# A change to a kernel

A Trainium2 kernel in Tile. Each change is traced through the code before it is run; then its result is given, and at the end why.

## The inputs

From the reference program:

~~~python
D_MODEL = 1024
BATCH = 1
SEQ = 128
DEPTH = 2
DEC_BATCH = 1
DEC_SEQ = 1024
PAST_LEN = 128
GRID_W = 64
MLA_HEADS = 8
Q_LORA = 256
KV_LORA = 128
QK_NOPE = 64
QK_ROPE = 32
V_HEAD = 64
QK_HEAD = QK_NOPE + QK_ROPE
MLA_W = MLA_HEADS * V_HEAD
CONV_W = 256
CONV_GROUPS = 4
RET_HEADS = 4
RET_DK = 64
RET_DV = 64
RET_W = RET_HEADS * RET_DV
RET_CHUNK = 128
MIX_W = MLA_W + CONV_W + RET_W
IN_COLS = Q_LORA + KV_LORA + QK_ROPE + 3 * CONV_W + 2 * RET_HEADS * RET_DK + 2 * RET_W
FFN_HIDDEN = ((8 * D_MODEL // 3 + 255) // 256) * 256
Q_BLOCK = 128
ROPE_THETA = 10000.0
EPS = 1e-6
kernel_name = "hybrid_mla_conv_retention_dit_step"
_drawn_inputs = setup_inputs
def setup_inputs(seed: int = 0) -> dict:
    key = jax.random.key(seed)
    ks = jax.random.split(key, 25)
    f32 = jnp.float32
    def nrm(k, shape, scale=1.0):
        return jax.random.normal(k, shape, f32) * scale
    def gain(k, shape):
        return 1.0 + 0.05 * jax.random.normal(k, shape, f32)
    p = 1.0 - jnp.power(2.0, -5.0 - jnp.arange(RET_HEADS, dtype=f32))
    decay_logit = jnp.log(p) - jnp.log1p(-p)
    return {
        "x_prompt": nrm(ks[0], (BATCH, SEQ, D_MODEL)),
        "x_sample": nrm(ks[1], (DEC_BATCH, DEC_SEQ, D_MODEL)),
        "cache_ckv": nrm(ks[2], (DEC_BATCH, DEPTH, PAST_LEN, KV_LORA)),
        "cache_kpe": nrm(ks[3], (DEC_BATCH, DEPTH, PAST_LEN, QK_ROPE)),
        "state_ret": nrm(ks[4], (DEC_BATCH, DEPTH, 2, RET_HEADS, RET_DK, RET_DV), 0.1),
        "c": nrm(ks[5], (DEC_BATCH, D_MODEL)),
        "c_ctx": nrm(ks[6], (D_MODEL,)),
        "ada_w": nrm(ks[7], (DEPTH, D_MODEL, 6 * D_MODEL), 0.3 * D_MODEL ** -0.5),
        "ada_b": nrm(ks[8], (DEPTH, 6 * D_MODEL), 0.01),
        "norm1_g": gain(ks[9], (DEPTH, D_MODEL)),
        "norm2_g": gain(ks[10], (DEPTH, D_MODEL)),
        "w_in": nrm(ks[11], (DEPTH, D_MODEL, IN_COLS), D_MODEL ** -0.5),
        "q_norm_g": gain(ks[12], (DEPTH, Q_LORA)),
        "kv_norm_g": gain(ks[13], (DEPTH, KV_LORA)),
        "w_q_up": nrm(ks[14], (DEPTH, Q_LORA, MLA_HEADS * QK_HEAD), Q_LORA ** -0.5),
        "w_kv_up": nrm(ks[15], (DEPTH, KV_LORA, MLA_HEADS * (QK_NOPE + V_HEAD)), KV_LORA ** -0.5),
        "q_head_norm_g": gain(ks[16], (DEPTH, QK_HEAD)),
        "k_head_norm_g": gain(ks[17], (DEPTH, QK_HEAD)),
        "conv_w": nrm(ks[18], (DEPTH, 3, CONV_W), 3 ** -0.5),
        "ret_decay_fwd": decay_logit[None, :] + nrm(ks[19], (DEPTH, RET_HEADS), 0.1),
        "ret_decay_bwd": decay_logit[None, :] + nrm(ks[20], (DEPTH, RET_HEADS), 0.1),
        "w_o": nrm(ks[21], (DEPTH, MIX_W, D_MODEL), MIX_W ** -0.5),
        "w_ffn_gate": nrm(ks[22], (DEPTH, D_MODEL, FFN_HIDDEN), D_MODEL ** -0.5),
        "w_ffn_up": nrm(ks[23], (DEPTH, D_MODEL, FFN_HIDDEN), D_MODEL ** -0.5),
        "w_ffn_down": nrm(ks[24], (DEPTH, FFN_HIDDEN, D_MODEL), FFN_HIDDEN ** -0.5),
    }
def setup_inputs(seed=0):
    import zlib
    import numpy as np
    out = dict(_drawn_inputs(seed))
    spreads = {}
    factors = {'cache_ckv': 8.0,
     'cache_kpe': 8.0,
     'state_ret': 8.0,
     'norm2_g': 4.689,
     'q_norm_g': 8.0,
     'q_head_norm_g': 8.0,
     'k_head_norm_g': 8.0}
    for name, (base, spread) in spreads.items():
        noise = np.random.default_rng([zlib.crc32(name.encode()), seed]).standard_normal(out[name].shape)
        drawn = base * np.exp(spread * noise) if base else spread * noise
        out[name] = __import__('jax').numpy.asarray(drawn.astype(out[name].dtype))
    for name, factor in factors.items():
        out[name] = (out[name] * factor).astype(out[name].dtype)
    return out
~~~

## The kernel

This version passes the check below. Parts that the changes do not touch are left out, as marked.

~~~python
from contextlib import ExitStack
import concourse.bass as bass
import concourse.tile as tile
from concourse import mybir
from concourse._compat import with_exitstack
F32 = mybir.dt.float32
F32R = mybir.dt.float32r
AF = mybir.ActivationFunctionType
ALU = mybir.AluOpType
AX = mybir.AxisListType
P = 128
L = 2
KD = 8
T = 1152
CH = 384
ORDER = (1, 2, 0)
HW = 288
HORDER = (1, 0)
NTT = 9
NH = 8
HID = 22
NP = HID // 2
DOWN = ((2, 3, 4, 5, 6), (7, 8, 9, 10, 11), (12, 13, 14, 15), (16, 17, 18, 19, 20), (21, 0, 1))
CORD = (2, 1, 0)
EPS = 1e-6
SCALE = 96.0 ** -0.5
NS, NW = 32, 12
IN_FM = ["rk0", "rk1", "rq0", "rq1", "rg0", "rg1", "q0", "q1", "kv",
         "gc0", "xi0", "gb0", "gc1", "xi1", "gb1"]
MAGIC = 0x5F3759DF
CT, CM, CB, RX = 0.7, 1.4, 0.7, 0.5
RA, RB, LEAD = 1.3, 1.0, 14
def segs(c):
    if c == 0:
        return [(0, 128, 0), (128, 384, 1)]
    return [(c * CH, (c + 1) * CH, 1)]
def span(c):
    return (c * CH, CH) if isinstance(c, int) else c
def subs(w):
    return [min(o, w - P) for o in range(0, w, P)]
COLS = [[[(0, 64, 0, 0), (128, 352, 64, 1)], [(64, 128, 0, 0), (352, 576, 64, 1)]],
        [[(576, 864, 0, 1)], [(864, 1152, 0, 1)]]]
NSP = [[(0, 352), (352, 224)], [(576, 288), (864, 288)]]
class Net:
    def __init__(self, ctx, tc, a, o):
        self.tc, self.nc, self.a, self.o = tc, tc.nc, a, o
        pool = lambda n, **k: ctx.enter_context(tc.tile_pool(name=n, **k))
        self.cp = pool("const", bufs=1)
        self.sp = pool("slots", bufs=NS)
        self.wp = pool("weights", bufs=2)
        self.tp = pool("temps", bufs=8)
        self.mp = pool("small", bufs=2)
        self.pm = pool("ps_mm", bufs=3, space=bass.MemoryType.PSUM)
        self.px = pool("ps_ax", bufs=5, space=bass.MemoryType.PSUM)
        self.n = 0
        self.after = None
        self.fin = None
        self.ready = []
    def _nm(self, s):
        self.n += 1
        return f"{s}_{self.n}"
    def S(self, name, shape=(P, T), dt=F32):
        return self.sp.tile(list(shape), dt, tag="S", name=self._nm(name))
    def Tt(self, name, shape=(P, CH), dt=F32):
        return self.tp.tile(list(shape), dt, tag="T", name=self._nm(name))
    def sm(self, name, shape, dt=F32, bufs=2):
        return self.mp.tile(list(shape), dt, tag=name, name=self._nm(name), bufs=bufs)
    def C(self, name, shape, dt=F32):
        return self.cp.tile(list(shape), dt, tag=name, name=self._nm(name))
    def mm(self, shape=(P, CH)):
        return self.pm.tile(list(shape), F32, tag="mm", name=self._nm("mm"))
    def ax(self, shape=(P, 512)):
        return self.px.tile(list(shape), F32, tag="ax", name=self._nm("ax"))
    def order(self):
        q = []
        for l in range(L):
            q += [("in", l, i) for i in range(len(IN_FM))]
            q += [("woa", l, m) for m in range(8)] + [("wob", l, j) for j in range(2)]
            q += [("wo", l, m) for m in range(8)]
            q += [("dn", l, g, m) for g in list(range(len(DOWN))) + [len(DOWN) - 1] for m in range(KD)]
        self.queue = q
        self.qpos = 0
    def wsrc(self, key):
        a = self.a
        k, l = key[0], key[1]
        if k == "in":
            return a["w_in_fm"][l, key[2]], 1024
        if k == "woa":
            return a["w_o"][l, key[2]][:, :768], 768
        if k == "wo":
            return a["w_o"][l, key[2]], 1024
        if k == "wob":
            return a["w_ob"][l, key[2]], 1024
        if k == "dn":
            n = len(DOWN[key[2]]) * P
            c = sum(map(len, DOWN[:key[2]])) * KD * P + key[3] * n
            return a["w_down"][l, :, c:c + n], n
        raise KeyError(key)
    def prep_next(self):
        if self.qpos >= len(self.queue):
            return
        key = self.queue[self.qpos]
        self.qpos += 1
        got = self.split(*self.wsrc(key))
        self.ready.append((key, got))
    def Wv(self, shape):
        n = 1
        for i in shape[1:]:
            n *= i
        names = "abc"[:len(shape) - 1]
        t = self.W()[:, :n]
        return t.rearrange(f"p ({' '.join(names)}) -> p {' '.join(names)}", **dict(zip(names[1:], shape[2:])))
    def split(self, src, n):
        raw = self.W()[:, :n]
        self.load(raw, src)
        if n <= 512:
            w = self.W(F32R)
            return self.hilo(raw, w[:, :n], w[:, 512:512 + n])
        return self.hilo(raw, self.W(F32R)[:, :n], self.W(F32R)[:, :n])
    def prep_unit(self, l, name, p, W):
        V = self.nc.vector
        t = lambda: self.Tt("r", (P, 512))
        a1, b1, a2, b2 = (t() for _ in range(4))
        for j, r in enumerate(((a1, b1), (a2, b2))):
            for i in range(2):
                self.load(r[i], self.a["w_" + name][l, 2 * p + j][:, 512 * i:512 * i + 512])
        yield
        def op(n, raw):
            w = self.W(F32R)
            W[n] = self.hilo(raw, w[:, 0:512], w[:, 512:1024])
        op("A11", a1)
        yield
        op("A12", b1)
        yield
        op("A22", b2)
        V.tensor_tensor(b2, a2, b2, op=ALU.add)
        yield
        op("S1", b2)
        V.tensor_tensor(a2, a1, a2, op=ALU.subtract)
        yield
        op("S3", a2)
        V.tensor_tensor(b2, b2, a1, op=ALU.subtract)
        yield
        op("S2", b2)
        V.tensor_tensor(b1, b1, b2, op=ALU.subtract)
        yield
        op("S4", b1)
        yield
    def load(self, dst, src):
        if self.after is None:
            return self.nc.sync.dma_start(out=dst, in_=src)
        with self.tc.issue_after(self.after):
            return self.nc.sync.dma_start(out=dst, in_=src)
    def W(self, dt=F32):
        return self.wp.tile([P, 1024], dt, tag="W", name=self._nm("W"), bufs=NW)
    def hilo(self, raw, hi, lo):
        self.nc.scalar.copy(hi, raw)
        self.nc.gpsimd.tensor_tensor(lo, raw, hi.bitcast(F32), op=ALU.subtract)
        return hi, lo
    def get(self, key, ahead=1):
        while not self.ready or (len(self.ready) <= ahead and self.qpos < len(self.queue)):
            self.prep_next()
        k, got = self.ready.pop(0)
        assert k == key, (k, key)
        return got
    def mm3(self, ps, terms, first=True, last=True):
        n = len(terms)
        for i, (wh, wl, xh, xl) in enumerate(terms):
            self.nc.tensor.matmul(ps, wh, xh, start=first and i == 0, stop=False)
            self.nc.tensor.matmul(ps, wh, xl, start=False, stop=False)
            self.nc.tensor.matmul(ps, wl, xh, start=False, stop=last and i == n - 1)
    def rsq(self, ms, shape):
        V = self.nc.vector
        y, t = self.sm("rsy", shape), self.sm("rst", shape)
        yi = y.bitcast(mybir.dt.int32)
        V.tensor_scalar(yi, ms.bitcast(mybir.dt.int32), 1, None, ALU.logical_shift_right)
        V.tensor_scalar(yi, yi, -1, MAGIC, ALU.mult, ALU.add)
        for _ in range(3):
            V.tensor_tensor(t, y, y, op=ALU.mult)
            V.scalar_tensor_tensor(t, t, -0.5, ms, ALU.mult, ALU.mult)
            V.scalar_tensor_tensor(y, t, 1.5, y, ALU.add, ALU.mult)
        return y
    def rms_sum(self, pc, sq, first, last, t0=0):
        pc = pc.rearrange("p a b -> p (a b)")
        ss = subs(sq.shape[1])
        for j, o in enumerate(ss):
            self.nc.tensor.matmul(pc, sq[:, o:o + P], self.unit[:, t0 + j, :pc.shape[1]],
                                  start=first and j == 0, stop=last and j == len(ss) - 1)
    def rms_bcast(self, pc, inv):
        return self.rms_rows(self.rms_rsq(pc, inv), pc.shape[2])
    def rms_rsq(self, pc, inv):
        n = pc.shape[1] * pc.shape[2]
        ms = self.sm("rsm", (P, n))
        self.nc.vector.tensor_scalar(ms, pc.rearrange("p a b -> p (a b)"), inv, EPS, ALU.mult, ALU.add)
        return self.rsq(ms, (P, n))
    def rms_rows(self, y, heads=1, width=CH):
        nc = self.nc
        R = self.ax()[:, :width]
# ... lines 199 to 226 left out
    def v(self, name, l):
        o, n = VEC[name]
        return self.vec[:, o + l * n:o + (l + 1) * n]
    def ada_start(self):
        nc = self.nc
        o, n = VEC["cond"]
        cond = self.vec[:, o:o + 16].rearrange("p (k i) -> p k i", i=2)
        self.sil = self.C("sil", (P, KD, 32))
        nc.gpsimd.memset(self.sil, 0.0)
        nc.scalar.activation(self.sil[:, :, 0:2], cond, AF.Silu)
        self.mod = [self.C(f"mod{l}", (P, 6, KD, 2)) for l in range(L)]
        self.ab = [self.C(f"ab{l}", (P, 2, KD, 2)) for l in range(L)]
    def ada_work(self, l, gs):
        nc = self.nc
        for g in gs:
            ps = self.ax()
            for k0 in range(0, KD, 2):
                ws = []
                for i in range(4):
                    w = self.W().rearrange("p (n m) -> p n m", n=2)
                    self.load(w, self.a["ada_w"][l, g, k0 + i // 2, :, 2 * (i % 2):2 * (i % 2) + 2, :])
                    ws.append(w)
                for _ in range(6):
                    yield
                for k in range(k0, k0 + 2):
                    for j in range(4):
                        nc.tensor.matmul(ps[32 * j:32 * j + 32, :], self.sil[:, k, :], ws[2 * (k - k0) + j // 2][:, j % 2],
                                         start=(k == 0), stop=(k == KD - 1))
                for _ in range(4):
                    yield
            self.ada_cols(l, g, ps)
            yield
# ... lines 259 to 276 left out
    def ada_half(self, e, ks):
        nc = self.nc
        ws = []
        for k in ks:
            w = self.S("aw", (P, 2, 512))
            i = self.load(w, self.a["ada_w"][0, 0, k, :, e::2, :])
            ws.append(w)
        self.after = i.ins
        return ws
    def ada_half_mm(self, ps, ws, ks=range(KD)):
        nc = self.nc
        for k in ks:
            for j in range(2):
                i = 32 * (2 * (k % 2) + j)
                nc.tensor.matmul(ps[i:i + 32, :], self.sil[:, k, :], ws[k][:, j], start=(k < 2), stop=(k >= KD - 2))
    def ada_half_cols(self, e, ps):
# ... lines 293 to 300 left out
        mod = self.mod[0]
        hs = slice(4 * e, 4 * e + 4)
        ab = self.v("ada_b", 0)[:, 0:16].rearrange("p (j h f) -> p h f j", j=2, h=2)[:, e]
        nc.vector.tensor_tensor(mod[:, 0:2, hs].rearrange("p j f i -> p f j i"), pc,
                                ab.unsqueeze(3).to_broadcast([P, 4, 2, 2]), op=ALU.add)
        nc.vector.scalar_tensor_tensor(self.ab[0][:, 0, hs], mod[:, 1, hs], 1.0,
                                       self.v("norm1", 0)[:, hs].unsqueeze(2).to_broadcast([P, 4, 2]), ALU.add, ALU.mult)
    def tick(self, n=1):
        for _ in range(n):
            next(self.side, None)
    def norm_alloc(self, n=KD):
        hi = [self.S("hh", dt=F32R) for _ in range(n)]
        lo = [self.S("hl", dt=F32R) for _ in range(n)]
        return hi, lo
    def norm_sq(self, x, c, engs=None):
        out = []
        for _ in self.norm_sq_steps(x, c, out, engs):
            pass
        return out[0]
    def norm_sq_steps(self, x, c, out, engs=None):
# ... lines 321 to 324 left out
        for k in range(KD):
# ... lines 326 to 329 left out
            else:
                (engs or (nc.vector, nc.gpsimd))[k % 2].tensor_tensor(sqs[k % 2], sqs[k % 2], t, op=ALU.add)
            if k == KD - 1:
                nc.vector.tensor_tensor(sqs[0], sqs[0], sqs[1], op=ALU.add)
                out.append(sqs[0])
            yield
    def norm_sum(self, sq):
        pc = self.ax((P, len(subs(sq.shape[1])), 1))
        self.rms_sum(pc, sq, True, True)
        return pc
    def norm_scale(self, sqs):
        return self.rms_bcast(self.norm_sum(sqs), 1.0 / 1024)
    def norm_rest(self, l, w, x, h, c, pc):
        self.norm_apply(l, w, x, h, c, self.rms_bcast(pc, 1.0 / 1024))
    def norm_apply(self, *args):
        for _ in self.norm_apply_steps(*args):
            pass
    def norm_apply_steps(self, l, w, x, h, c, y, ks=range(KD)):
        nc = self.nc
        s = slice(c * CH, (c + 1) * CH)
        for k in ks:
            t = self.Tt("xn")
            lo = h[1][k]
            for t0, t1, i in segs(c):
                A, B = self.ab[l][:, w, k, i:i + 1], self.mod[l][:, 3 * w, k, i:i + 1]
# ... lines 355 to 365 left out
    def fm(self, w, x, nk, c, ps, k0=0, k1=None):
        wh, wl = w
        s = slice(c * CH, (c + 1) * CH)
        k1 = nk if k1 is None else k1
        self.mm3(ps, [(wh[:, k * P:(k + 1) * P], wl[:, k * P:(k + 1) * P], x[0][k][:, s], x[1][k][:, s])
                      for k in range(k0, k1)], k0 == 0, k1 == nk)
    def decays(self, l):
# ... lines 373 to 376 left out
        V = nc.vector
# ... lines 378 to 469 left out
        def normed(c, y):
            cs = slice(c * CH, (c + 1) * CH)
            for p in range(2):
                r = self.rms_rows(y[:, 6 * p:6 * p + 6], 2)
                nc.vector.tensor_tensor(out[p][:, cs], out[p][:, cs], r, op=ALU.mult)
                nc.vector.tensor_tensor(out[p][:, cs], out[p][:, cs], rg[p][:, cs], op=ALU.mult)
                if c == 2:
                    mix[2 + p] = self.spill(out[p])
                yield
# ... lines 479 to 527 left out
    def in_start(self, l):
        nc, a = self.nc, self.a
        R = {}
# ... lines 531 to 558 left out
    def rk_tiles(self, l, R):
        i = len(R["rk"])
        if i < 2:
            R["rk"].append(self.S("rk"))
            R.setdefault("wrk", []).append(self.get(("in", l, i), ahead=1 - i))
    def rk_out(self, R, i, c, ps):
        self.nc.scalar.mul(R["rk"][i][:, c * CH:(c + 1) * CH], ps, 0.125)
    def tm_out(self, R, n, ps):
        nc = self.nc
        nc.scalar.copy(R["kpe"][:, n, :], ps[:, 0:32])
        for j in range(2):
            nc.vector.tensor_copy(R["rvt"][j][:, n, :], ps[:, 32 + j * P:32 + (j + 1) * P])
    def in_first(self, x, ya, R, load_x):
# ... lines 572 to 590 left out
        self.fm(R["wrk"][0], h, KD, a, pr[0], 0, 4)
        yb = self.rms_rsq(self.norm_sum(sb), 1.0 / 1024)
        self.fm(R["wrk"][1], h, KD, a, pr[1], 0, 4)
        yb = self.rms_rows(yb)
        self.norm_apply(0, 0, x, h, b, yb, half[0])
        pm = self.ax()
        self.ada_half_mm(pm, w1)
# ... lines 598 to 602 left out
        for i in range(2):
            self.fm(R["wrk"][i], h, KD, a, pr[i], 4, KD)
            self.rk_out(R, i, a, pr[i])
            if i == 0:
                self.norm_apply(0, 0, x, h, b, yb, half[1])
        for n, ps in zip(tms, pt):
            self._tm(ps, h, sl(n), R["tw"], half[1])
# ... lines 610 to 621 left out
    def in_proj(self, l, h, R, ticks):
# ... lines 623 to 627 left out
        def step(n):
            for _ in range(n):
                while bg and next(bg[0], bg) is bg:
                    bg.pop(0)
        yc = {}
        for i in range(2, len(IN_FM)):
            name = IN_FM[i]
            kind, j = name[:2], int(name[2]) if name[2:] else int(name[1]) if name[1:].isdigit() else 0
            w = self.get(("in", l, i))
            if kind in ("rq", "rg", "gc"):
                dst = self.S(name)
# ... lines 639 to 701 left out
    def spill(self, t):
        d = self.tc.dram_tile([P, T], F32, name=self._nm("spill"))
        self.nc.sync.dma_start(out=d, in_=t)
        return d
    def _tm(self, ps, h, s, tw, ks=range(KD)):
        nc = self.nc
        for k in ks:
            th, tl = tw[k // 3][0][:, k % 3], tw[k // 3][1][:, k % 3]
            nc.tensor.matmul(ps, h[0][k][:, s], th, start=(k == 0), stop=False)
            nc.tensor.matmul(ps, h[0][k][:, s], tl, start=False, stop=False)
            nc.tensor.matmul(ps, h[1][k][:, s], th, start=False, stop=(k == KD - 1))
    def conv_u(self, gc, u, ps, c):
        cs = slice(c * CH, (c + 1) * CH)
        self.nc.vector.tensor_tensor(u[:, cs], gc[:, cs], ps, op=ALU.mult)
    def conv_y(self, l, j, u, y):
        nc = self.nc
        o, _ = VEC["conv"]
        w = [self.vec[:, o + l * 6 + t * 2 + j:o + l * 6 + t * 2 + j + 1] for t in range(3)]
        nc.scalar.activation(y, u, AF.Copy, scale=w[1])
        for a, b in ((0, P), (P, T)):
            nc.vector.scalar_tensor_tensor(y[:, a + 1:b], u[:, a:b - 1], w[0], y[:, a + 1:b], ALU.mult, ALU.add)
            nc.vector.scalar_tensor_tensor(y[:, a:b - 1], u[:, a + 1:b], w[2], y[:, a:b - 1], ALU.mult, ALU.add)
    def gain_split(self, ps, g, hi, lo):
        self.nc.scalar.activation(hi, ps, AF.Copy, scale=g)
        self.nc.vector.scalar_tensor_tensor(lo, ps, g, hi.bitcast(F32), ALU.mult, ALU.subtract)
    def lat_sum(self, ps, pc, first, last, t0, more=None):
        sq = self.Tt("lsq")
        self.nc.scalar.activation(sq, ps, AF.Square)
        if more is not None:
            self.nc.vector.tensor_tensor(sq, sq, more, op=ALU.add)
        self.rms_sum(pc, sq, first, last, t0)
# ... lines 733 to 761 left out
        def fold(dst, gg):
            for i in range(2):
                for half in range(2):
                    nc.vector.tensor_tensor(
                        dst[:, i, :, half * 16:half * 16 + 16], cs[:, i],
                        gg[:, half * 16:half * 16 + 16].unsqueeze(1).to_broadcast([P, 8, 16]), op=ALU.mult)
# ... lines 768 to 784 left out
    def rope(self, x, tab, out=None):
        nc = self.nc
        out = x if out is None else out
        sh = [P, 4, x.shape[2], 32]
        t1, t2 = self.Tt("rp1", sh), self.Tt("rp2", sh)
        nc.vector.tensor_tensor(t1, x, tab[:, 0].unsqueeze(2).to_broadcast(sh), op=ALU.mult)
        nc.vector.tensor_tensor(t2, x, tab[:, 1].unsqueeze(2).to_broadcast(sh), op=ALU.mult)
        nc.vector.tensor_tensor(out[:, :, :, 0:16], t1[:, :, :, 0:16], t2[:, :, :, 16:32], op=ALU.subtract)
        nc.vector.tensor_tensor(out[:, :, :, 16:32], t2[:, :, :, 0:16], t1[:, :, :, 16:32], op=ALU.add)
    def rope_steps(self, x, tab):
        V = self.nc.vector
        sh = [P, 4, x.shape[2], 32]
        t1, t2 = self.Tt("rp1", sh), self.Tt("rp2", sh)
        V.tensor_tensor(t1, x, tab[:, 0].unsqueeze(2).to_broadcast(sh), op=ALU.mult)
        V.tensor_tensor(t2, x, tab[:, 1].unsqueeze(2).to_broadcast(sh), op=ALU.mult)
        yield
        V.tensor_tensor(x[:, :, :, 0:16], t1[:, :, :, 0:16], t2[:, :, :, 16:32], op=ALU.subtract)
        V.tensor_tensor(x[:, :, :, 16:32], t2[:, :, :, 0:16], t1[:, :, :, 16:32], op=ALU.add)
        yield
    def pair_weights(self, l, p, R):
        if ("w", p) not in R:
            raw = self.W()[:, :640]
            self.nc.sync.dma_start(out=raw, in_=self.a["w_qkv"][l, p])
            R["w", p] = self.S("qwh", (P, 640), F32R), self.S("qwl", (P, 640), F32R)
            self.hilo(raw, *R["w", p])
        return R["w", p]
    def pair_prep(self, l, p, R):
# ... lines 812 to 824 left out
        def tm(t, i):
            if i == 0:
                return pr[:, (0 if t is q else 2):(2 if t is q else 4), :]
            b = min((i - 1) // 4, 1)
            return t[b][:, i - 1 - 4 * b]
# ... lines 830 to 857 left out
        V, G = nc.vector, nc.gpsimd
# ... lines 859 to 886 left out
    def attn_tile(self, p, R):
        if ("attn", p) not in R:
            R["attn", p] = self.S("attn")
        return R["attn", p]
# ... lines 891 to 936 left out
    def gains(self, l):
        o, _ = VEC["ghead"]
        return self.vec[0:96, o + 2 * l:o + 2 * l + 1], self.vec[0:96, o + 2 * l + 1:o + 2 * l + 2]
# ... lines 940 to 1018 left out
    def finish(self):
        if self.fin is not None:
            self.fin()
        self.fin = None
# ... lines 1023 to 1041 left out
    def attention(self, l, R, x):
        mix = R["mix"]
        A = R["A"] = []
        self.pair_weights(l, 1, R)
        def heads():
            for h in range(1, NH):
                while h > 1 and ("ready", h // 2) not in R or h > self.head_lim:
                    yield 0
                yield from self.head_prep(l, h, R)
        def pairs():
            for p in range(1, 4):
                yield from self.pair_prep(l, p, R)
                if p < 3:
                    self.pair_weights(l, p + 1, R)
                yield
                yield
                R["ready", p] = True
                yield from self.prompt(l, p, R)
            while self.head_lim < 7:
                yield
            yield from self.mix_load(mix, range(6), A)
        hs, ps = heads(), pairs()
        acc = [0.0, 0.0]
        for h in range(NH):
            self.head_lim = h
            while ("T", h) not in R:
                if not next(hs):
                    next(ps)
            if h == NH - 1:
                while len(self.ready) < 2:
                    self.prep_next()
            self.head_lim = h + 1
            for kt, _ in enumerate(self.head_main(l, h, R)):
# ... lines 1075 to 1078 left out
                while acc[0] > 0:
                    w = next(hs, 0)
                    if w == 0:
                        acc[1] += acc[0] * RX
# ... lines 1083 to 1089 left out
    def mix_split(self, raw):
        out = [None, None]
        for H in HORDER:
            t = self.S("mh", (P, 2, 2 * HW), F32R)
            out[H] = t[:, 0], t[:, 1]
            for c in range(2):
                s = slice(c * HW, (c + 1) * HW)
                src = raw[:, 2 * HW * H + c * HW:2 * HW * H + (c + 1) * HW]
                self.nc.scalar.copy(t[:, 0, s], src)
                self.nc.vector.tensor_tensor(t[:, 1, s], src, t[:, 0, s].bitcast(F32), op=ALU.subtract)
        return out
    def mix_load(self, mix, js, A):
        for j in js:
            while mix[j] is None:
                yield
            raw = self.S("mr")
            self.nc.sync.dma_start(out=raw, in_=mix[j])
            A.append(self.mix_split(raw))
            yield
    def resid(self, x, m, ps, l, j, c):
        for t0, t1, i in segs(c):
            self.nc.vector.scalar_tensor_tensor(
                x[m][:, t0:t1], ps[:, t0 - c * CH:t1 - c * CH], self.mod[l][:, j, m, i:i + 1], x[m][:, t0:t1],
                ALU.mult, ALU.add)
    def w_o(self, l, R, x):
        A = R["A"]
        def group(ws, ts, H, m, c):
            ps = (self.ax if c else self.mm)((P, HW))
            s = slice(c * HW, (c + 1) * HW)
            self.mm3(ps, [(wh, wl, t[H][0][:, s], t[H][1][:, s]) for (wh, wl), t in zip(ws, ts)])
            self.resid_half(x, m, ps, l, 2, H, c)
        def rows(w, n):
            return [tuple(v[:, k * P:(k + 1) * P] for v in w) for k in range(n)]
        def first(H):
            for m in range(KD):
                w = self.get(("woa", l, m))
                for c in range(2):
                    group(rows(w, 6), A, H, m, c)
                    self.finish()
            for p in (2, 3):
                A.append(self.mix_split(R["attn", p]))
            ws = [self.get(("wob", l, j), ahead=1 - j) for j in range(2)]
            for m in range(KD):
                for c in range(2):
                    group([tuple(v[:, m * P:(m + 1) * P] for v in w) for w in ws], A[6:], H, m, c)
                if m > KD - 3:
                    self.prep_next()
                yield
        def other(H):
            for m in range(KD):
                w = self.get(("wo", l, m), ahead=1 if m < KD - 1 else 0)
                for c in range(2):
                    group(rows(w, 8), A, H, m, c)
                yield
        return lambda H: first(H) if H == HORDER[0] else other(H)
    def resid_half(self, x, m, ps, l, j, H, c):
        a = 2 * HW * H + HW * c
        cols = [(0, P, 0, 0), (P, HW, P, 1)] if a == 0 else [(a, a + HW, 0, 1)]
        for t0, t1, p0, i in cols:
            self.nc.vector.scalar_tensor_tensor(
                x[m][:, t0:t1], ps[:, p0:p0 + t1 - t0], self.mod[l][:, j, m, i:i + 1], x[m][:, t0:t1],
                ALU.mult, ALU.add)
    def boundary(self, tail, l, x, h, head):
        inv = 1.0 / 1024
        a, b, c = CORD
        sa, sb, sc = [], [], []
        qa, qb, qc = (self.norm_sq_steps(x, i, o) for i, o in ((a, sa), (b, sb), (c, sc)))
        na = iter(())
        for i, m in tail:
            if i == a:
                next(qa)
                continue
            next(qb)
            next(qc)
            if m == 0:
                y = self.rms_rsq(self.norm_sum(sa[0]), inv)
            elif m == 1:
                na = self.norm_apply_steps(l, 0, x, h, a, self.rms_rows(y))
            else:
                next(na)
        for _ in na:
            pass
        yb = self.rms_rsq(self.norm_sum(sb[0]), inv)
        head(a, 0)
        yb = self.rms_rows(yb)
        head(a, 1)
        self.norm_apply(l, 0, x, h, b, yb)
        head(a, 2)
        yc = self.rms_rsq(self.norm_sum(sc[0]), inv)
        head(a, 3)
        yc = self.rms_rows(yc)
        head(b, 0)
        head(b, 1)
        self.norm_apply(l, 0, x, h, c, yc)
        head(b, 2)
        head(b, 3)
        for i in range(4):
            head(c, i)
    def half_sq(self, x, H, out):
        g = [self.norm_sq_steps(x, s, out) for s in NSP[H]]
        for _ in zip(*g):
            yield
    def half_rsq(self, H, sqs):
        out = []
        for n, sq in enumerate(sqs):
            y = self.rms_rsq(self.norm_sum(sq), 1.0 / 1024)
            k = self.sm(f"yh{H}{n}", (P, 3), bufs=1)
            self.nc.vector.tensor_copy(k[:, :y.shape[1]], y)
            out.append(k)
        return out
    def half_apply(self, l, x, H, ys, h):
        nc = self.nc
        R = [self.rms_rows(y, 1, w) for y, (_, w) in zip(ys, NSP[H])]
        ab, mod = self.ab[l][:, 1], self.mod[l][:, 3]
        for kp in range(4):
            b = self.S("hb", (P, 4, HW))
            for e in range(2):
                k = kp + 4 * e
                for c in range(2):
                    for t0, t1, p0, i in COLS[H][c]:
                        n = 0 if t1 <= NSP[H][1][0] else 1
                        o = t0 - NSP[H][n][0]
                        nc.vector.scalar_tensor_tensor(b[:, (1 - c, 2 + c)[e], p0:p0 + t1 - t0], x[k][:, t0:t1],
                                                       ab[:, k, i:i + 1], R[n][:, o:o + t1 - t0], ALU.mult, ALU.mult)
                v = b[:, 2 * e:2 * e + 2]
                for lo, hi, i in ((0, 64, 0), (64, HW, 1)) if H == 0 else ((0, HW, 1),):
                    nc.scalar.activation(v[:, :, lo:hi], v[:, :, lo:hi], AF.Identity, bias=mod[:, k, i:i + 1])
            t = self.S("ht", (P, 4, HW))
            B12, B11, B21, B22 = (b[:, i] for i in range(4))
            V = nc.vector
            V.tensor_tensor(t[:, 0], B12, B11, op=ALU.subtract)
            V.tensor_tensor(t[:, 1], B22, t[:, 0], op=ALU.subtract)
            V.tensor_tensor(t[:, 2], B22, B12, op=ALU.subtract)
            V.tensor_tensor(t[:, 3], B21, t[:, 1], op=ALU.subtract)
            th, tl = self.hilo(t, self.S("hth", (P, 4, HW), F32R), self.S("htl", (P, 4, HW), F32R))
            if kp % 2 == 0:
                X, Y, Z = (self.S(n, (P, 4, HW), F32R) for n in ("hx", "hy", "hz"))
                bh, bl = [(X, 0), (X, 1), (X, 2)], [(Y, 0), (Y, 1), (Y, 2)]
                cuts = [(1, 4, X[:, 0:3], Y[:, 0:3])]
            else:
                bh, bl = [(X, 3), (Z, 0), (Z, 1)], [(Y, 3), (Z, 2), (Z, 3)]
                cuts = [(1, 2, X[:, 3:4], Y[:, 3:4]), (2, 4, Z[:, 0:2], Z[:, 2:4])]
            for i0, i1, hi, lo in cuts:
                nc.scalar.copy(hi, b[:, i0:i1])
                V.tensor_tensor(lo, b[:, i0:i1], hi.bitcast(F32), op=ALU.subtract)
            ops = {f"T{i + 1}": (th[:, i], tl[:, i]) for i in range(4)}
            for n, (xh, ih), (xl, il) in zip(("B11", "B21", "B22"), bh, bl):
                ops[n] = (xh[:, ih], xl[:, il])
            h.append(ops)
            yield
    def gate_up(self, W, h, first=False):
        nc, V = self.nc, self.nc.vector
        out = self.S("gu", (P, 4, HW))
        c11, c12, c21, c22 = (out[:, i] for i in range(4))
        u = [self.Tt("u", (P, 2, HW)) for _ in range(2)]
        m1, u2, t5, t7 = (u[i // 2][:, i % 2] for i in range(4))
        add = lambda o, x, ps: V.tensor_tensor(o, x, ps, op=ALU.add)
        def p1(ps):
            nc.scalar.copy(m1, ps)
        def p7(ps):
            add(t7, u2, ps)
            add(c22, t5, ps)
        todo = [("A11", "B11", p1), ("A12", "B21", lambda ps: add(c11, m1, ps)), ("S2", "T2", lambda ps: add(u2, m1, ps)),
                ("S1", "T1", lambda ps: add(t5, u2, ps)), ("S3", "T3", p7), ("S4", "B22", lambda ps: add(c12, t5, ps)),
                ("A22", "T4", lambda ps: add(c21, t7, ps))]
        n = 4 if first else 1
        for i0 in [0] + list(range(n, 7)):
            some = todo[i0:i0 + (n if i0 == 0 else 1)]
            ps = [(self.mm if (i0 + i) % 2 else self.ax)((P, HW)) for i in range(len(some))]
            for k in range(4):
                d = slice(k * P, (k + 1) * P)
                for p, (a, b, _) in zip(ps, some):
                    self.mm3(p, [(W[a][0][:, d], W[a][1][:, d], *h[k][b])], k == 0, k == 3)
            for p, (_, _, done) in zip(ps, some):
                done(p)
            for _ in some:
                yield None
        yield out
    def hidden(self, l, hs, units, prep, beside, gd):
        nc = self.nc
        prods = [(u, n) for u in range(len(units)) for n in ("gate", "up")]
        g = {}
        for i, (u, n) in enumerate(prods):
            p, halves = units[u]
            W, nxt = prep[i][0], prep[i + 1][1] if i + 1 < len(prods) else iter(())
            side = beside.get(u, iter(()))
            t = 0
            for _ in prep[i][1]:
                pass
            next(nxt, None)
            for H in halves:
                for o in self.gate_up(W, hs[H], i == 0):
                    if o is not None:
                        break
                    t += 1
                    if len(halves) == 1 or t not in (1, 3, 6, 8, 10, 12, 14):
                        next(nxt, None)
                    if t % 3 == 0 or u:
                        next(side, None)
                if n == "gate":
                    nc.scalar.activation(o, o, AF.Silu)
                    g[H] = o
                    continue
                v = g.pop(H)
                for jj in range(2):
                    s = slice(2 * jj, 2 * jj + 2)
                    nc.vector.tensor_tensor(v[:, s], v[:, s], o[:, s], op=ALU.mult)
                if p not in gd:
                    gd[p] = self.tc.dram_tile([P, 2, T], F32, name=self._nm("gd"))
                if H == 0:
                    w = v.rearrange("p (j c) n -> p j c n", j=2)
                    for t0, n0, p0 in ((0, 64, 0), (128, 224, 64)):
                        for jj in range(2):
                            d = gd[p][:, jj, t0:t0 + 2 * n0].rearrange("p (c n) -> p c n", c=2)
                            nc.sync.dma_start(out=d, in_=w[:, jj, :, p0:p0 + n0])
                else:
                    nc.sync.dma_start(out=gd[p][:, :, 576:1152], in_=v.rearrange("p (j c) n -> p j (c n)", j=2))
            if n == "up":
                for _ in side:
                    pass
            if i == len(prods) - 2:
                self.prep_next()
    def g_load(self, gd, tiles, out, chunks):
        nc = self.nc
        for t in tiles:
            raw = self.S("gr")
            nc.sync.dma_start(out=raw, in_=gd[t // 2][:, t % 2, :])
            hi, lo = self.S("gh", dt=F32R), self.S("gl", dt=F32R)
            out.append((hi, lo))
            for s in [slice(c * CH, (c + 1) * CH) for c in chunks] or [slice(0, T)]:
                nc.scalar.copy(hi[:, s], raw[:, s])
                nc.vector.tensor_tensor(lo[:, s], raw[:, s], hi[:, s].bitcast(F32), op=ALU.subtract)
            yield
    def down(self, l, x, xd, gd, first, out):
        g = first
        for gi in range(len(DOWN) - 1):
            nxt = []
            ld = self.g_load(gd, DOWN[gi + 1], nxt, ())
            for m in range(KD):
                w = self.get(("dn", l, gi, m))
                if gi == 0:
                    for k in range(m + 1 if m else 0, min(m + 2, KD)):
                        self.nc.sync.dma_start(out=x[k], in_=xd[:, k, :])
                for c in range(3):
                    self.down_mm(l, x, w, g, m, c)
                    if gi or m > 3:
                        self.tick(2)
                if gi or m > 1:
                    next(ld, None)
            for _ in ld:
                pass
            g = nxt
        def tail():
            for cs in (CORD[:1], CORD[1:]):
                for m in range(KD):
                    w = self.get(("dn", l, len(DOWN) - 1, m), ahead=1 if cs[0] == CORD[0] or m < KD - 2 else 0)
                    for c in cs:
                        self.down_mm(l, x, w, g, m, c)
                        if out is not None:
                            s = slice(c * CH, (c + 1) * CH)
                            self.nc.sync.dma_start(out=out[:, m, s], in_=x[m][:, s])
                    yield cs[0], m
        return tail()
    def down_mm(self, l, x, w, g, m, c):
        ps = self.mm()
        s = slice(c * CH, (c + 1) * CH)
        self.mm3(ps, [(w[0][:, j * P:(j + 1) * P], w[1][:, j * P:(j + 1) * P], hi[:, s], lo[:, s])
                      for j, (hi, lo) in enumerate(g)])
        self.resid(x, m, ps, l, 5, c)
    def mixer(self, l, x, o_tail):
        a, b = HORDER
        sa, sb = [], []
        for _ in zip(o_tail(a), self.half_sq(x, a, sa)):
            pass
        hs = {a: [], b: []}
        qb = self.half_sq(x, b, sb)
        units = [(0, (a,))] + [(p, (a, b)) for p in range(1, NP)] + [(0, (b,))]
        prep = []
        for p, _ in units:
            for n in ("gate", "up"):
                W = {}
                prep.append((W, self.prep_unit(l, n, p, W)))
        ga = None
        for m, _ in enumerate(o_tail(b)):
            next(prep[0][1], None)
            if m == 0:
                ya = self.half_rsq(a, sa)
                ga = self.half_apply(l, x, a, ya, hs[a])
            else:
                next(ga, None)
            next(qb)
        for _ in qb:
            pass
        yb = self.half_rsq(b, sb)
        xd = self.tc.dram_tile([P, KD, T], F32, name=self._nm("xmid"))
        for k in range(KD):
            self.nc.sync.dma_start(out=xd[:, k, :], in_=x[k])
        gd = {}
        first = []
        ld = self.g_load(gd, DOWN[0], first, CORD)
        self.hidden(l, hs, units, prep, {0: self.half_apply(l, x, b, yb, hs[b]), len(units) - 1: ld}, gd)
        x = [self.S("x") for _ in range(KD)]
        if l + 1 < L:
            self.side = self.ada_work(l + 1, range(3))
        return x, self.down(l, x, xd, gd, first, self.o["yT"] if l == L - 1 else None)
    def run(self):
        nc, a = self.nc, self.a
        self.order()
        self.consts()
        self.ada_start()
        x = [self.S("x") for _ in range(KD)]
        def load_x(c):
            s = slice(c * CH, (c + 1) * CH)
            for k in range(KD):
                self.load(x[k][:, s], a["xT"][:, k, s])
        load_x(ORDER[0])
        self.side = iter(())
        y = self.norm_scale(self.norm_sq(x, ORDER[0]))
        ya = self.S("ya", (P, CH))
        nc.scalar.copy(ya, y)
        w0 = self.ada_half(0, range(4))
        self.R = self.in_start(0)
        w0 += self.ada_half(0, range(4, KD))
        pm = self.ax()
        self.ada_half_mm(pm, w0)
        self.ada_half_cols(0, pm)
        tail = None
        spill = a["xT"]
        for l in range(L):
            if l == 0:
                self.side = self.ada_work(0, (1, 2))
            else:
                for _ in self.side:
                    pass
            R = self.R
            R["rk"] = []
            if l == 0:
                h = self.in_first(x, ya, R, load_x)
            else:
                h = self.norm_alloc()
                self.boundary(tail, l, x, h, lambda c, i: self.in_chunk(l, h, R, c, i))
                spill = self.tc.dram_tile([P, KD, T], F32, name="xspill")
                for k in range(KD):
                    nc.sync.dma_start(out=spill[:, k, :], in_=x[k])
            self.after = None
            self.in_proj(l, h, R, 2 if l == 0 else 0)
            for _ in self.side:
                pass
            self.attention(l, R, x)
            x = [self.S("x") for _ in range(KD)]
            for k in range(KD):
                nc.sync.dma_start(out=x[k], in_=spill[:, k, :])
            x, tail = self.mixer(l, x, self.w_o(l, R, x))
            if l + 1 < L:
                self.R = self.in_start(l + 1)
        for _ in tail:
            pass
_W = [("norm1", 8, L), ("norm2", 8, L), ("q_norm", 2, L), ("kv_norm", 1, L), ("ghead", 2, L), ("grope", 64, L),
      ("conv", 6, L), ("decay", 8, L), ("ada_b", 48, L), ("cond", 16, 1), ("sel", 8, 1), ("sel2", 4, 1), ("kidx", 2, 1), ("eye8", 8, 1)]
VEC, _o = {}, 0
for _n, _c, _k in _W:
    VEC[_n] = (_o, _c)
    _o += _c * _k
NVEC = _o
@with_exitstack
def trunk(ctx: ExitStack, tc: tile.TileContext, a, o):
    Net(ctx, tc, a, o).run()
def host_arrays(i):
    import numpy as np
    g = {k: np.asarray(v) for k, v in i.items()}
    out = {}
    def cont(x):
        return np.ascontiguousarray(x)
    def ktiles(w):
        return w.reshape(w.shape[0] // P, P, w.shape[1]).transpose(1, 0, 2)
    xs = np.concatenate([g["x_prompt"][0], g["x_sample"][0]], axis=0)
    out["xT"] = cont(xs.T.reshape(KD, P, T).transpose(1, 0, 2))
    perm = np.concatenate([np.arange(0, 8), np.arange(16, 24), np.arange(8, 16), np.arange(24, 32)])
    off = {"q0": 0, "q1": 128, "kv": 256, "gb0": 416, "gb1": 544, "gc0": 672, "gc1": 800, "xi0": 928, "xi1": 1056,
           "rq0": 1184, "rq1": 1312, "rk0": 1440, "rk1": 1568, "rg0": 1952, "rg1": 2080}
    w = g["w_in"]
    out["w_in_fm"] = cont(np.stack([np.stack([ktiles(w[l][:, off[n]:off[n] + P]).reshape(P, KD * P) for n in IN_FM])
                                    for l in range(L)]))
    tmc = np.concatenate([384 + perm, np.arange(1696, 1952)])
    out["w_in_tm"] = cont(np.stack([ktiles(w[l][:, tmc]) for l in range(L)]))
    hperm = np.concatenate([np.arange(64), 64 + perm])
    qkv = []
    for l in range(L):
        row = []
        for p in range(4):
            cq = np.concatenate([(2 * p + j) * 96 + hperm for j in range(2)])
            ck = np.concatenate([(2 * p + j) * 128 + np.arange(64) for j in range(2)]
                                + [(2 * p + j) * 128 + 64 + np.arange(64) for j in range(2)])
            row.append(np.concatenate([ktiles(g["w_q_up"][l][:, cq]).reshape(P, 384), g["w_kv_up"][l][:, ck]], axis=1))
        qkv.append(np.stack(row))
    out["w_qkv"] = cont(np.stack(qkv))
    rows = np.concatenate([np.arange(512, 768), np.arange(768, 1024), np.arange(0, 512)])
    out["w_o"] = cont(np.stack([np.stack([ktiles(g["w_o"][l][rows][:, m * P:(m + 1) * P]).reshape(P, 8 * P)
                                          for m in range(KD)]) for l in range(L)]))
    out["w_ob"] = cont(g["w_o"][:, 256:512, :].reshape(L, 2, P, 1024))
    for n in ("gate", "up"):
        w = g["w_ffn_" + n]
        out["w_" + n] = cont(np.stack([np.stack([ktiles(w[l][:, t * P:(t + 1) * P]).reshape(P, KD * P)
                                                 for t in range(HID)]) for l in range(L)]))
    wd = g["w_ffn_down"].reshape(L, HID, P, KD, P)
    out["w_down"] = cont(np.concatenate([wd[:, list(t)].transpose(0, 2, 3, 1, 4).reshape(L, P, -1) for t in DOWN], axis=2))
    out["ada_w"] = cont(g["ada_w"].reshape(L, KD, P, 3, 4, 512).transpose(0, 3, 1, 2, 4, 5))
    out["ckv_ctx"] = cont(g["cache_ckv"][0].transpose(0, 2, 1))
    out["kpe_ctx"] = cont(g["cache_kpe"][0][:, :, perm])
    out["state_ret"] = cont(g["state_ret"][0].transpose(0, 1, 3, 2, 4))
    f32 = np.float32
    cols = []
    def cl(x, n):
        cols.append(x.reshape(L * n, P).T)
    cl(g["norm1_g"], 8)
    cl(g["norm2_g"], 8)
    cl(g["q_norm_g"], 2)
    cl(g["kv_norm_g"], 1)
    gh = np.ones((P, L, 2), f32)
    gh[0:64, :, 0] = g["q_head_norm_g"][:, 0:64].T
    gh[0:64, :, 1] = g["k_head_norm_g"][:, 0:64].T
    cols.append(gh.reshape(P, L * 2))
    gr = np.stack([g["q_head_norm_g"][:, 64 + perm], g["k_head_norm_g"][:, 64 + perm]], axis=1)
    cols.append(np.broadcast_to(gr.reshape(1, L * 64), (P, L * 64)))
    cols.append(g["conv_w"].reshape(L, 3, 2, P).transpose(3, 0, 1, 2).reshape(P, L * 6))
    dec = np.stack([g["ret_decay_fwd"], g["ret_decay_bwd"]], axis=1)
    cols.append(np.broadcast_to(dec.reshape(1, L * 8), (P, L * 8)))
    cols.append(g["ada_b"].reshape(L * 48, P).T)
    cols.append(np.stack([g["c_ctx"], g["c"][0]]).reshape(2, KD, P).transpose(2, 1, 0).reshape(P, 16))
    sel = np.zeros((P, 8), f32)
    for j in range(8):
        sel[32 * (j // 2) + j % 2, j] = 1.0
    cols.append(sel)
    cols.append(sel[:, 0:4] + sel[:, 4:8])
    idx = np.arange(P, dtype=f32)
    cols.append(np.stack([127 - idx, idx], axis=1))
    eye = np.zeros((P, 8), f32)
    eye[:8] = np.eye(8, dtype=f32)
    cols.append(eye)
    out["vecs"] = cont(np.concatenate(cols, axis=1))
    out["ident"] = np.eye(P, dtype=f32)
    kk, qq = idx[:, None], idx[None, :]
    out["ret_tab"] = cont(np.stack([np.abs(qq - kk), (qq >= kk).astype(f32), (kk >= qq).astype(f32),
                                    np.broadcast_to(qq + 1, (P, P)), np.broadcast_to(128 - qq, (P, P))],
                                   axis=1).astype(f32))
    pos = np.arange(1024)
    freqs = np.power(f32(10000.0), -np.arange(0, 16, 2, dtype=f32) / f32(16))
    ang = np.concatenate([(pos // 64).astype(f32)[:, None] * freqs, (pos % 64).astype(f32)[:, None] * freqs], axis=1)
    ang = ang.reshape(8, P, 16).transpose(1, 0, 2)
    out["rope"] = cont(np.stack([np.cos(ang), np.sin(ang)], axis=1).astype(f32))
    return out
_OUTS = {"yT": (P, KD, T), "ckv": (L, P, P), "kpe": (L, P, 32), "state": (L, P, 4, 64)}
def kernel(**inputs):
    import numpy as _np
    import concourse.bacc as _bacc
    import concourse.tile as _tile
    from concourse.bass_utils import run_bass_kernel_spmd as _run
    nc = _bacc.Bacc("TRN2", target_bir_lowering=False, num_devices=1, dynamic_dma_scratch_size=1024)
    host = host_arrays(inputs)
    arrays, a, o = {}, {}, {}
    for name, v in host.items():
        arrays[f"in_{name}"] = v
        a[name] = nc.dram_tensor(f"in_{name}", v.shape, F32, kind="ExternalInput").ap()
    for name, shape in _OUTS.items():
        o[name] = nc.dram_tensor(f"out_{name}", shape, F32, kind="ExternalOutput").ap()
    with _tile.TileContext(nc) as tc:
        trunk(tc, a, o)
    r = _run(nc, [arrays], core_ids=[0]).results[0]
    y = _np.asarray(r["out_yT"]).transpose(2, 1, 0).reshape(T, 1024)
    inv = _np.concatenate([_np.arange(0, 8), _np.arange(16, 24), _np.arange(8, 16), _np.arange(24, 32)])
    ckv = _np.asarray(r["out_ckv"]).transpose(0, 2, 1)[None]
# ... lines 1561 to 1565 left out
~~~

## The check

Each version is built for the chip and then run in the instruction-level simulator with its race detector on. The run must end, and the outputs must be finite and agree with the reference within bounds. A version can fail by a data race, a semaphore race, a deadlock, NaN or inf, wrong values, a read of memory that it has not written, or a refusal by the build. The simulator fills memory that was never written with NaN and refuses most reads of bytes that still belong to an earlier tile. Tile gives a tile its slot at its first write; tiles of one tag take their slots in the order in which the code first writes them, while other ready work may be reordered; a deadlock over slots is found when the kernel is built.

## Change 1, to the kernel above

~~~diff
--- before.py
+++ after.py
@@ -20,7 +20,7 @@
 NH = 8
 HID = 22
 NP = HID // 2
-DOWN = ((2, 3, 4, 5, 6), (7, 8, 9, 10, 11), (12, 13, 14, 15), (16, 17, 18, 19, 20), (21, 0, 1))
+DOWN = ((4, 5, 6, 7, 8), (9, 10, 11, 12, 13), (14, 15, 16, 17), (18, 19, 20, 21, 2), (3, 0, 1))
 CORD = (2, 1, 0)
 EPS = 1e-6
 SCALE = 96.0 ** -0.5
@@ -1284,7 +1284,7 @@
                     t += 1
                     if len(halves) == 1 or t not in (1, 3, 6, 8, 10, 12, 14):
                         next(nxt, None)
-                    if t % 3 == 0 or u:
+                    if t == 3 or u > 1:
                         next(side, None)
                 if n == "gate":
                     nc.scalar.activation(o, o, AF.Silu)
@@ -1304,7 +1304,7 @@
                             nc.sync.dma_start(out=d, in_=w[:, jj, :, p0:p0 + n0])
                 else:
                     nc.sync.dma_start(out=gd[p][:, :, 576:1152], in_=v.rearrange("p (j c) n -> p j (c n)", j=2))
-            if n == "up":
+            if n == "up" and beside.get(u + 1) is not side:
                 for _ in side:
                     pass
             if i == len(prods) - 2:
@@ -1363,7 +1363,7 @@
             pass
         hs = {a: [], b: []}
         qb = self.half_sq(x, b, sb)
-        units = [(0, (a,))] + [(p, (a, b)) for p in range(1, NP)] + [(0, (b,))]
+        units = [(0, (a,)), (1, (a,))] + [(p, (a, b)) for p in range(2, NP)] + [(0, (b,)), (1, (b,))]
         prep = []
         for p, _ in units:
             for n in ("gate", "up"):
@@ -1385,9 +1385,10 @@
         for k in range(KD):
             self.nc.sync.dma_start(out=xd[:, k, :], in_=x[k])
         gd = {}
+        late = self.half_apply(l, x, b, yb, hs[b])
         first = []
         ld = self.g_load(gd, DOWN[0], first, CORD)
-        self.hidden(l, hs, units, prep, {0: self.half_apply(l, x, b, yb, hs[b]), len(units) - 1: ld}, gd)
+        self.hidden(l, hs, units, prep, {0: late, 1: late, len(units) - 1: ld}, gd)
         x = [self.S("x") for _ in range(KD)]
         if l + 1 < L:
             self.side = self.ada_work(l + 1, range(3))
~~~

### Trace

1. The hunks in diff order.
   - `DOWN`: new grouping of the 22 hidden tiles, used by `wsrc`, `down`, `g_load` and the host's `w_down`.
   - Side stepping: `t == 3 or u > 1` replaces `t % 3 == 0 or u`. It paces `half_apply` (tag "S") and `g_load`.
   - Drain: now guarded by `beside.get(u + 1) is not side`.
   - `units`: pair 1 is split by half, like pair 0. This affects `prep`, tag "W", tag "T" and the `gd` tiles.
   - `late`: one generator under keys 0 and 1, while `ld` stays at the last key.

2. `DOWN` coverage. 4..8, 9..13, 14..17, 18..21 with 2, then 3, 0, 1 name all 22 tiles once. Lengths stay 5, 5, 4, 5, 3, so the offsets in `wsrc` match the host concatenation built from the same constant. The four-tile group has n = 512 and the last has 384; both fit the halves of one W tile.

3. Units and products. There are 2 + 9 + 2 = 13 units and 26 products, and `prep` is built from `units`, so it also has 26 entries. A single-half product calls `next(nxt)` once before its loop and seven times in it. `prep_unit` yields eight times, and the next product drains it. All seven weight names exist before `gate_up` reads them.

4. Is `hs[b]` complete before use? At u=0, `late` steps at t=3 of gate (kp 0) and of up (kp 1). Since `beside.get(1) is side`, it is not drained. At u=1 the same steps give kp 2 and kp 3; `beside.get(2)` is None, so the drain runs. Units 0 and 1 read only `hs[a]`, which received four steps during `o_tail(b)`. Unit 2 is the first with half b and finds four entries.

5. Does `late` see the right `x`? The generator received the old list as an argument, and the later `x = [...]` only rebinds the name. The stores to `xd` precede `hidden`. All reads of old `x` end in unit 1.

6. Slots of tag "S", 32 in all, counted in code order.
   - Start: 8 x + 14 for `hs[a]` = 22, plus one gate output = 23.
   - kp 0 adds b, t, th, tl, X, Y: at most 29. After it, with Z still unwritten: 6 + 14 + 4 + 1 = 25.
   - Unit 0 up: 26 with its output. kp 1 brings b to 27, x drops it to 25, and t, th, tl reach 28; Z is first written after t's last read. After it: 27.
   - Unit 1 gate: 4 + 14 + 7 + 1 = 26. kp 2: b 27, then 25, then t, th, tl, X, Y give 30 at most. After it, with Z still unwritten: 28.
   - Unit 1 up: 29. kp 3: b 30, x drops it to 28, and t, th, tl reach 31; of the X group only Z is first written here, after t's last read. After it: 14 + 14 + 2 = 30.
   - Unit 2: 28 plus two gate outputs and one up output = 31.

   The peak of 31 fits, and no allocation needs a release that comes later in code.

7. The slower `late` keeps its two `rms_rows` results longer. Are they a slot hazard? The printed `R = self.ax()[:, :width]` puts them in "ax"; the fill and the return are in left-out lines of `rms_rows`. So two of five banks stay held; a later product takes one PSUM tile and frees it in its `done`, so three suffice. In "T", four "r" tiles and two "u" tiles make 6 of 8. Each product's fresh "r" tiles replace ones whose last reads came earlier in code. The first `late` step, with the "ax" allocations, keeps its place at t=3 of unit 0 gate. This placement fits.

8. Tag "W", 12 slots. In a single-half unit a product holds seven operands; by step t it has emitted at least t products and t new operands, so the count stays near seven or eight. Single-half units in a row repeat the unit 0 pattern. `prep_next` at i = 24 adds three tiles: 7 + 3 = 10.

9. `gd` contents. `gd[0]` and `gd[1]` are created in units 0 and 1 by half 1, columns 576:1152. Units 11 and 12 write half 0 through `p not in gd`, without a new tile. `ld` runs in unit 12 and reads tiles 4..8, that is `gd[2]`, `gd[3]`, `gd[4]`, finished in units 2 to 4. Had `DOWN[0]` still begun at tile 2, it would have met the unfinished `gd[1]`; it does not. Tiles 2 and 3 load during `gi` 2 and 3, after `hidden`.

10. Does `ld` fit at the end? `hs[a]` is dead after unit 10. 14 for `hs[b]`, 10 for gh and gl, one gr and two outputs give 27. In unit 12, `u > 1` steps `ld` at every t, 14 times for five tiles, and the drain follows. `down` then peaks at 8 + 10 + 10 + 1 = 29, with group sizes unchanged.

11. Being on one queue does not order a DMA's read behind an earlier DMA's write, by the Trainium skill's "DMA: Bandwidth & Descriptors"; such a dependent DMA needs the earlier one's semaphore. The stores and loads of `gd` name the same tracked DRAM tiles, so the write-to-read dependency is visible and is waited on.

12. Weighing. No fault was found. The riskiest new access is the delayed read of pair 1's `gd[1]`, closed by `DOWN` placing tiles 2 and 3 in its last two groups; next is the 31-slot peak at kp 3, which fits with one slot to spare. The forecast is a pass, with slot scheduling as the remaining risk.

Verdict before the run: it passes the check (chance of passing: 88 in 100).

### Result

The version passed the check. It also gave the right result on a Trainium2 chip.

## Why change 1 passed

A near version produced NaN or inf:

~~~text
NonfiniteError: gd_1489_8043 has 73728 nan elements, 50%
~~~

From that version to this one:

~~~diff
--- before.py
+++ after.py
@@ -21,5 +21,5 @@
 HID = 22
 NP = HID // 2
-DOWN = ((2, 3, 4, 5, 6), (7, 8, 9, 10, 11), (12, 13, 14, 15), (16, 17, 18, 19, 20), (21, 0, 1))
+DOWN = ((4, 5, 6, 7, 8), (9, 10, 11, 12, 13), (14, 15, 16, 17), (18, 19, 20, 21, 2), (3, 0, 1))
 CORD = (2, 1, 0)
 EPS = 1e-6
~~~

The riskiest effect of splitting pair 1 by half is on `gd[1]`. Unit 1 writes only its columns 576:1152, and columns 0:576 are stored at the end of unit 12. `ld` already runs in unit 12, because `u > 1` steps it there. `g_load` issues `in_=gd[t // 2][:, t % 2, :]` over all 1152 columns. Tile's dependency tracking orders a read only behind writes earlier in code, so a load placed before the store gets no protection.

The line that keeps this right is `DOWN = ((4, 5, 6, 7, 8), ...`. The first group reads only `gd[2]`, `gd[3]` and `gd[4]`, finished in units 2 to 4. Tiles 2, 3, 0 and 1 are loaded inside `down`, after `hidden`.

The near version differs only in that line. Its first group starts with tiles 2 and 3, both in `gd[1]`. The message fits: one tile's read is 128 × 1152 = 147456 elements, and 73728 = 128 × 576 is exactly 50%, the missing half 0. The rule comes from the code plus the check's NaN fill of unwritten memory. The old kernel was protected by writing pair 1 whole in unit 1.

The trace in hindsight. The forecast was right. Step 9 decided it: it named `gd[1]` as the tile that the old `DOWN[0]` "would have met" unfinished, which the near version's run confirms. The recount agrees: eight yields against one plus seven steps, the 31-slot peak at kp 3 of half b, 31 in unit 2, 10 W tiles at `prep_next`, 27 and 29 slots later. Step 7 rested on the printed `self.ax()` of `rms_rows`. The pass, which includes the build where slot deadlocks are found, settles that the 31-slot peak and the longer-held `rms_rows` results cause no deadlock; the chip run also gave the right result.

To carry over. When a change delays part of a DRAM tile's writes, list every full-width load of that tile and check that the last partial store stands before it in code order. Follow grouping constants such as `DOWN` as well, since they decide which tiles the first loads touch.
